# A change to a kernel

A Trainium2 kernel in Tile. Each change is traced through the code before it is run; then its result is given, and at the end why.

## The inputs

From the reference program:

~~~python
D_MODEL = 2048
BATCH = 1
SEQ = 256
DEPTH = 2
C_A = 512
H_B = 16
HEAD_DIM = 64
C_B = H_B * HEAD_DIM
C_C = 512
POOL_WINDOWS = (2, 4, 8, 16)
N_POOL_GROUPS = len(POOL_WINDOWS)
C_G = C_C // N_POOL_GROUPS
MIX_WIDTH = C_A + C_B + C_C
IN_WIDTH = 2 * C_A + 3 * C_B + C_C
CONV_WIDTH = 31
CONV_HALF = CONV_WIDTH // 2
DILATED_PATTERNS = ((128, 1), (512, 4), (2048, 16))
ATTN_BLOCK = 64
ROT_DIM = HEAD_DIM // 4
ROPE_THETA = 500000.0
FFN_HIDDEN = int(math.ceil((8 * D_MODEL / 3) / 256) * 256)
EPS = 1e-6
NEG = -1e30
kernel_name = "hybrid_conv_dilatedattn_pool_encoder"
_drawn_inputs = setup_inputs
def setup_inputs(seed: int = 0) -> dict:
    key = jax.random.key(seed)
    ks = jax.random.split(key, 20)
    f32 = jnp.float32
    def nrm(k, shape, scale):
        return jax.random.normal(k, shape, f32) * scale
    def gain(k, shape):
        return 1.0 + 0.05 * jax.random.normal(k, shape, f32)
    return {
        "x": jax.random.normal(ks[0], (BATCH, SEQ, D_MODEL), f32),
        "w_in": nrm(ks[1], (DEPTH, D_MODEL, IN_WIDTH), D_MODEL ** -0.5),
        "conv_w": nrm(ks[2], (DEPTH, CONV_WIDTH, C_A), CONV_WIDTH ** -0.5),
        "conv_b": nrm(ks[3], (DEPTH, C_A), 0.02),
        "conv_ln_g": gain(ks[4], (DEPTH, C_A)),
        "conv_ln_b": nrm(ks[5], (DEPTH, C_A), 0.02),
        "pool_w": nrm(ks[6], (DEPTH, N_POOL_GROUPS, C_G, C_G), C_G ** -0.5),
        "pool_scale": gain(ks[7], (DEPTH, C_C)),
        "g_mix": gain(ks[8], (DEPTH, MIX_WIDTH)),
        "w_out": nrm(ks[9], (DEPTH, MIX_WIDTH, D_MODEL), MIX_WIDTH ** -0.5),
        "g_pre_mix": gain(ks[10], (DEPTH, D_MODEL)),
        "g_post_mix": gain(ks[11], (DEPTH, D_MODEL)),
        "g_pre_ffn": gain(ks[12], (DEPTH, D_MODEL)),
        "g_post_ffn": gain(ks[13], (DEPTH, D_MODEL)),
        "w_gate": nrm(ks[14], (DEPTH, D_MODEL, FFN_HIDDEN), D_MODEL ** -0.5),
        "w_up": nrm(ks[15], (DEPTH, D_MODEL, FFN_HIDDEN), D_MODEL ** -0.5),
        "w_down": nrm(ks[16], (DEPTH, FFN_HIDDEN, D_MODEL), FFN_HIDDEN ** -0.5),
    }
def setup_inputs(seed=0):
    import zlib
    import numpy as np
    out = dict(_drawn_inputs(seed))
    spreads = {}
    factors = {'conv_ln_b': 4.083}
    for name, (base, spread) in spreads.items():
        noise = np.random.default_rng([zlib.crc32(name.encode()), seed]).standard_normal(out[name].shape)
        drawn = base * np.exp(spread * noise) if base else spread * noise
        out[name] = __import__('jax').numpy.asarray(drawn.astype(out[name].dtype))
    for name, factor in factors.items():
        out[name] = (out[name] * factor).astype(out[name].dtype)
    return out
~~~

## The kernel

This version passes the check below.

~~~python
from contextlib import ExitStack
import concourse.bass as bass
import concourse.tile as tile
from concourse import mybir
from concourse._compat import with_exitstack
F32 = mybir.dt.float32
F32R = mybir.dt.float32r
AF = mybir.ActivationFunctionType
ALU = mybir.AluOpType
AX = mybir.AxisListType
P = 128
S = 256
NT = S // P
D = 2048
KD = D // P
DEPTH = 2
C_A = 512
C_B = 1024
HALF_B = C_B // 2
HD = 64
ROT = 16
NHH = HALF_B // HD
FFN = 5632
CW = 31
CPAD = CW // 2
EPS = 1e-6
NB = 512
WIN_POOL = (2, 4, 8, 16)
LAG = 4
AHEAD = 3
RING = 8
RAW = 5
WARM = 3
@with_exitstack
def hybrid_encoder_kernel(
    ctx: ExitStack,
    tc: tile.TileContext,
    x, w_in, conv_w, conv_b, conv_ln_g, conv_ln_b, pool_w, pool_scale, g_mix,
    w_out, g_pre_mix, g_post_mix, g_pre_ffn, g_post_ffn, w_gate, w_up, w_down,
    c_ident, c_mask, c_rope, c_pool, out,
):
    nc = tc.nc
    ctx.enter_context(tc.manual_schedule())
    cst = ctx.enter_context(tc.tile_pool(name="cst", bufs=1))
    xp = ctx.enter_context(tc.tile_pool(name="xp", bufs=1))
    s4 = ctx.enter_context(tc.tile_pool(name="s4", bufs=22))
    s2 = ctx.enter_context(tc.tile_pool(name="s2", bufs=4))
    sm = ctx.enter_context(tc.tile_pool(name="sm", bufs=4))
    rawp = ctx.enter_context(tc.tile_pool(name="rawp", bufs=RAW))
    hlp = ctx.enter_context(tc.tile_pool(name="hlp", bufs=RING))
    acc0 = ctx.enter_context(tc.tile_pool(name="acc0", bufs=2, space=bass.MemoryType.PSUM))
    acc1 = ctx.enter_context(tc.tile_pool(name="acc1", bufs=2, space=bass.MemoryType.PSUM))
    trp = ctx.enter_context(tc.tile_pool(name="trp", bufs=2, space=bass.MemoryType.PSUM))
    scp = ctx.enter_context(tc.tile_pool(name="scp", bufs=1, space=bass.MemoryType.PSUM))
    pop = ctx.enter_context(tc.tile_pool(name="pop", bufs=1, space=bass.MemoryType.PSUM))
    accp = (acc0, acc1)
    class Job:
        def __init__(self, w, c0, kts, stat, done):
            self.w, self.c0, self.kts, self.stat, self.done = w, c0, kts, stat, done
            self.ps = [None, None]
    groups = []
    segments = []
    def add_jobs(jobs):
        for job in jobs:
            n = len(job.kts)
            for i in range(0, n, 2):
                groups.append((job, i))
    raw_t = {}
    hl_t = {}
    ptr = {"dma": 0, "prep": 0}
    def emit_dma(g):
        job, i = groups[g]
        k0 = job.kts[i][0]
        assert job.kts[i + 1][0] == k0 + 1
        t = rawp.tile([P, 2, NB], F32, tag="raw", name="raw")
        nc.sync.dma_start(
            t,
            job.w[k0 * P : (k0 + 2) * P, job.c0 : job.c0 + NB].rearrange(
                "(k p) n -> p k n", p=P
            ),
        )
        raw_t[g] = t
    def emit_prep(g):
        raw = raw_t.pop(g)
        hl = hlp.tile([P, 2, 2, NB], F32R, tag="hl", name="hl")
        if g == 0:
            nc.vector.tensor_copy(hl[:, 0], raw)
        else:
            nc.scalar.activation(hl[:, 0], raw, AF.Copy)
        nc.vector.tensor_tensor(hl[:, 1], raw, hl[:, 0].bitcast(F32), ALU.subtract)
        hl_t[g] = hl
    def pump(limit, tail):
        while ptr["prep"] < min(limit, len(groups)) and ptr["prep"] < tail + RING:
            while ptr["dma"] < min(ptr["prep"] + RAW, len(groups)):
                emit_dma(ptr["dma"])
                ptr["dma"] += 1
            emit_prep(ptr["prep"])
            ptr["prep"] += 1
    def emit_mm(g, t):
        job, i = groups[g]
        n = len(job.kts)
        if i == 0:
            job.ps[t] = accp[t].tile([P, NB], F32, tag=f"acc{t}", name=f"acc{t}")
        ps = job.ps[t]
        hl = hl_t[g]
        for j in range(2):
            xh, xl = job.stat(t, job.kts[i + j][1])
            first = i + j == 0
            last = i + j == n - 1
            nc.tensor.matmul(ps, xh, hl[:, 0, j], start=first, stop=False)
            nc.tensor.matmul(ps, xh, hl[:, 1, j], start=False, stop=False)
            nc.tensor.matmul(ps, xl, hl[:, 0, j], start=False, stop=last)
        if t == 1:
            hl_t.pop(g)
        if i + 2 >= n:
            job.ps[t] = None
            job.done(t, ps)
    tasks = []
    clock = {"step": 0}
    def spawn(gen, delay=0):
        tasks.append([clock["step"] + delay, gen])
    def run_tasks():
        i = 0
        while i < len(tasks):
            due, gen = tasks[i]
            if due <= clock["step"]:
                try:
                    w = next(gen)
                    tasks[i][0] = clock["step"] + (w or 1)
                except StopIteration:
                    tasks.pop(i)
                    continue
            i += 1
        clock["step"] += 1
    def rsqrt_mean(ss, n, cols, name):
        tot = ss
        if cols > 1:
            tot = sm.tile([P, 1], F32, tag="tot", name="tot")
            nc.vector.tensor_reduce(tot, ss, AX.X, ALU.add)
        ms = sm.tile([P, 1], F32, tag="ms", name="ms")
        nc.gpsimd.tensor_scalar(ms, tot, 1.0 / n, EPS, ALU.mult, ALU.add)
        rs = sm.tile([P, 1], F32, tag=name, name=name)
        nc.gpsimd.tensor_tensor(rs, ms, half_neg, ALU.pow)
        return rs
    def sumsq(dst, src):
        junk = s2.tile([P, NB], mybir.dt.bfloat16, tag="junk", name="junk", bufs=1)
        nc.scalar.activation(junk, src, AF.Square, accum_out=dst)
    def transpose4(srcs, dst, gcol):
        pst = trp.tile([P, 4, P], F32, tag="tr", name="tr")
        for j in range(4):
            nc.tensor.transpose(pst[:, j], srcs[j], ident)
        if gcol is None:
            nc.scalar.activation(dst[:, 0], pst, AF.Copy)
            nc.vector.tensor_tensor(dst[:, 1], pst, dst[:, 0].bitcast(F32), ALU.subtract)
        else:
            for j in range(4):
                g = gT[:, gcol + j : gcol + j + 1]
                nc.scalar.activation(dst[:, 0, j], pst[:, j], AF.Copy, scale=g)
            for j in range(4):
                g = gT[:, gcol + j : gcol + j + 1]
                nc.vector.scalar_tensor_tensor(
                    dst[:, 1, j], pst[:, j], g, dst[:, 0, j].bitcast(F32),
                    ALU.mult, ALU.subtract,
                )
    def blocks4(ap):
        return [ap[:, j * P : (j + 1) * P] for j in range(4)]
    def hl_tile(name):
        return s4.tile([P, 2, 4, P], F32R, tag="s4", name=name)
    def buf4(name, shape=(P, NT, NB)):
        return s4.tile(list(shape), F32, tag="s4", name=name)
    xT = {}
    yT = {}
    fT = {}
    rs_in = {}
    def stat_of(store):
        def stat(t, k):
            tl = store[t, k // 4]
            return tl[:, 0, k % 4], tl[:, 1, k % 4]
        return stat
    def xT_first(t, b):
        d = hl_tile("xT")
        transpose4(blocks4(xt[t, b]), d, 4 * b)
        xT[t, b] = d
    outs = {}
    oss = {}
    gpost = {}
    gpre = {}
    xg = {}
    def load_gain(src, l, dst):
        for h in range(2):
            g = s4.tile([P, 2, NB], F32, tag="s4", name="gain")
            nc.sync.dma_start(
                g, src[l, h * 1024 : (h + 1) * 1024].rearrange("(a n) -> a n", a=2)
                .partition_broadcast(P)
            )
            dst[h] = g
    def out_chunk_final(t, n):
        o = outs[n][:, t]
        if n == 0:
            oss[t] = sm.tile([P, 4], F32, tag=f"oss{t}", name="oss")
        sumsq(oss[t][:, n : n + 1], o)
        if n < 3:
            gain_chunk(t, n)
    def gain_chunk(t, n, eng=nc.gpsimd):
        o = outs[n][:, t]
        eng.tensor_tensor(o, o, gpost[n // 2][:, n % 2], ALU.mult)
    rs_post = {}
    def residual_scale(t):
        rs_post[t] = rsqrt_mean(oss[t], D, 4, f"rsp{t}")
    def x_update(t, n):
        nc.vector.scalar_tensor_tensor(
            xt[t, n], outs[n][:, t], rs_post[t], xt[t, n], ALU.mult, ALU.add
        )
    def x_gain(t, n, eng):
        g = s2.tile([P, NB], F32, tag="s2", name="xg")
        eng.tensor_tensor(g, xt[t, n], gpre[n // 2][:, n % 2], ALU.mult)
        xg[t, n] = g
    def x_store(t, n):
        nc.sync.dma_start(
            out[0, t * P : (t + 1) * P, n * NB : (n + 1) * NB], xt[t, n]
        )
    def xT_next(t, n):
        d = hl_tile("xT")
        transpose4(blocks4(xg.pop((t, n))), d, None)
        xT[t, n] = d
    ssx = {}
    def pre_sumsq(t, ns):
        if 0 in ns:
            ssx[t] = sm.tile([P, 4], F32, tag="ssx", name="ssx")
        for n in ns:
            sumsq(ssx[t][:, n : n + 1], xt[t, n])
    def pre_scale(t):
        ss = ssx[t]
        rs_in[t] = rsqrt_mean(ss, D, 4, f"rsin{t}")
    def mixer_jobs(l):
        st = {}
        bc = {}
        def load_layer():
            lnp = s4.tile([P, 2, NB], F32, tag="s4", name="lnp")
            nc.sync.dma_start(lnp[:, 0], conv_ln_g[l].partition_broadcast(P))
            nc.sync.dma_start(lnp[:, 1], conv_ln_b[l].partition_broadcast(P))
            pq = s4.tile([P, 2, NB], F32, tag="s4", name="pq")
            psc = pq[:, 0]
            nc.sync.dma_start(psc, pool_scale[l].partition_broadcast(P))
            pw = pq[:, 1].rearrange("p (g d) -> p g d", g=4)
            nc.sync.dma_start(pw, pool_w[l].rearrange("g c d -> c g d"))
            pm = []
            for t in range(NT):
                m = s4.tile([P, 4, S], F32, tag="s4", name="pm")
                nc.sync.dma_start(m, c_pool[:, t * P : (t + 1) * P].rearrange("g p s -> p g s"))
                pm.append(m)
            bc.update(lnp=lnp, psc=psc, pw=pw, pm=pm)
        def gate_done(t, ps):
            if t == 0:
                st["sig"] = buf4("sig")
            nc.scalar.activation(st["sig"][:, t], ps, AF.Sigmoid, scale=rs_in[t])
        def a_done(t, ps):
            if t == 0:
                st["h"] = buf4("h")
                st["hT"] = buf4("hT", (P, 4, S))
            nc.vector.scalar_tensor_tensor(
                st["h"][:, t], ps, rs_in[t], st["sig"][:, t], ALU.mult, ALU.mult
            )
            spawn(a_transpose(t), 2)
        def a_transpose(t):
            pst = trp.tile([P, 4, P], F32, tag="tr", name="tr")
            for j in range(4):
                nc.tensor.transpose(pst[:, j], st["h"][:, t, j * P : (j + 1) * P], ident)
            nc.scalar.activation(
                st["hT"][:, :, t * P : (t + 1) * P], pst, AF.Copy
            )
            if t == NT - 1:
                spawn(conv_task(), 1)
            return
            yield
        def conv_task():
            acc = buf4("cacc", (P, 4, S))
            n = 0
            for k in [CPAD] + [k for k in range(CW) if k != CPAD]:
                lo, hi = max(0, CPAD - k), min(S, S + CPAD - k)
                for c in range(4):
                    w = cwT[:, c, l * CW + k : l * CW + k + 1]
                    src = st["hT"][:, c, lo + k - CPAD : hi + k - CPAD]
                    if k == CPAD:
                        b = gT[:, G_CB + l * 4 + c : G_CB + l * 4 + c + 1]
                        nc.vector.tensor_scalar(acc[:, c], src, w, b, ALU.mult, ALU.add)
                    else:
                        nc.vector.scalar_tensor_tensor(
                            acc[:, c, lo:hi], src, w, acc[:, c, lo:hi], ALU.mult, ALU.add
                        )
                    n += 1
                    if n % 7 in (0, 3):
                        yield
            yA = buf4("yA")
            st["yA"] = yA
            for t in range(NT):
                yield 2
                pst = trp.tile([P, 4, P], F32, tag="tr", name="tr")
                for c in range(4):
                    nc.tensor.transpose(pst[:, c], acc[:, c, t * P : (t + 1) * P], ident)
                yield
                bs = sm.tile([P, 6], F32, tag="bs", name="bs")
                nc.vector.bn_stats(bs, pst.rearrange("p a b -> p (a b)"))
                mv = sm.tile([P, 2], F32, tag="mv", name="mv")
                nc.vector.bn_aggr(mv, bs)
                ve = sm.tile([P, 1], F32, tag="ve", name="ve")
                nc.gpsimd.tensor_scalar(ve, mv[:, 1:2], EPS, None, ALU.add)
                rstd = sm.tile([P, 1], F32, tag="rstd", name="rstd")
                nc.gpsimd.tensor_tensor(rstd, ve, half_neg, ALU.pow)
                yield
                y = yA[:, t]
                nc.vector.tensor_scalar(
                    y, pst.rearrange("p a b -> p (a b)"), mv[:, 0:1], rstd,
                    ALU.subtract, ALU.mult,
                )
                nc.gpsimd.tensor_tensor(y, y, bc["lnp"][:, 0], ALU.mult)
                nc.gpsimd.tensor_tensor(y, y, bc["lnp"][:, 1], ALU.add)
            yield 1
            for t in range(NT):
                nc.scalar.activation(yA[:, t], yA[:, t], AF.Silu)
            for t in range(NT):
                y = yA[:, t]
                ss = sm.tile([P, 1], F32, tag="ssA", name="ssA")
                sumsq(ss, y)
                rs = rsqrt_mean(ss, C_A, 1, "rsA")
                yield
                nc.scalar.activation(y, y, AF.Copy, scale=rs)
                yield
                d = hl_tile("yTA")
                transpose4(blocks4(y), d, G_MX + l * KD)
                yT[t, 0] = d
        def pool_done(t, ps):
            if t == 0:
                st["u"] = buf4("u")
            nc.scalar.activation(st["u"][:, t], ps, AF.Copy, scale=rs_in[t])
            if t == NT - 1:
                spawn(pool_task(), 2)
        def pool_task():
            pT = buf4("pT", (P, 4, S))
            for hf in range(2):
                pst = trp.tile([P, 2, S], F32, tag="tr", name="tr")
                for gi in range(2):
                    g = 2 * hf + gi
                    for t in range(NT):
                        nc.tensor.matmul(
                            pst[:, gi], st["u"][:, t, g * P : (g + 1) * P],
                            bc["pm"][t][:, g], start=t == 0, stop=t == NT - 1,
                        )
                nc.scalar.activation(pT[:, 2 * hf : 2 * hf + 2], pst, AF.Copy)
                yield
            yC = buf4("yC")
            yield
            for t in range(NT):
                pst = trp.tile([P, 4, P], F32, tag="tr", name="tr")
                for g in range(4):
                    nc.tensor.matmul(
                        pst[:, g], pT[:, g, t * P : (t + 1) * P], bc["pw"][:, g],
                        start=True, stop=True,
                    )
                y = yC[:, t]
                nc.vector.tensor_tensor(
                    y, pst.rearrange("p a b -> p (a b)"), bc["psc"], ALU.mult
                )
                ss = sm.tile([P, 1], F32, tag="ssC", name="ssC")
                sumsq(ss, y)
                rs = rsqrt_mean(ss, C_A, 1, "rsC")
                yield 2
                nc.scalar.activation(y, y, AF.Copy, scale=rs)
                yield
                d = hl_tile("yTC")
                transpose4(blocks4(y), d, G_MX + l * KD + 12)
                yT[t, 3] = d
        ysq = {}
        def qk_done(which, hf):
            def done(t, ps):
                if t == 0:
                    st[which, hf] = buf4(which)
                    st[which + "T", hf] = [
                        s4.tile([P, 4, S], F32R, tag="s4", name=which + "T") for _ in range(2)
                    ]
                z = st[which, hf][:, t]
                nc.scalar.activation(z, ps, AF.Copy, scale=rs_in[t])
                zr = z.rearrange("p (h e) -> p h e", e=HD)[:, :, :ROT]
                tab = sm.tile([P, 2, NHH, ROT], F32, tag="rtmp", name="rtmp", bufs=1)
                for c in range(2):
                    cb = rope[:, t, c].unsqueeze(1).to_broadcast([P, NHH, ROT])
                    nc.gpsimd.tensor_tensor(tab[:, c], zr, cb, ALU.mult)
                hr = ROT // 2
                nc.gpsimd.tensor_tensor(
                    zr[:, :, :hr], tab[:, 0, :, :hr], tab[:, 1, :, hr:], ALU.subtract
                )
                nc.gpsimd.tensor_tensor(
                    zr[:, :, hr:], tab[:, 0, :, hr:], tab[:, 1, :, :hr], ALU.add
                )
                spawn(qk_transpose(which, hf, t), 3)
            return done
        def qk_transpose(which, hf, t):
            pst = trp.tile([P, 4, P], F32, tag="tr", name="tr")
            for j in range(4):
                nc.tensor.transpose(
                    pst[:, j], st[which, hf][:, t, j * P : (j + 1) * P], ident
                )
            hi, lo = (a[:, :, t * P : (t + 1) * P] for a in st[which + "T", hf])
            nc.scalar.activation(hi, pst, AF.Copy)
            nc.vector.tensor_tensor(lo, pst, hi.bitcast(F32), ALU.subtract)
            return
            yield
        def v_done(hf):
            def done(t, ps):
                if t == 0:
                    st["v", hf] = buf4("v")
                nc.scalar.activation(st["v", hf][:, t], ps, AF.Copy, scale=rs_in[t])
            return done
        def head_task(hf, h):
            qT, kT, v = st["qT", hf], st["kT", hf], st["v", hf]
            pr, r0 = h // 2, (h % 2) * HD
            if h == 0:
                st["yB", hf] = buf4("yB")
            if h % 4 == 0:
                st["den", hf, h // 4] = sm.tile([P, NT, 4], F32, tag="den", name="den")
            den = st["den", hf, h // 4]
            sc = scp.tile([P, NT, S], F32, tag="sc", name="sc")
            pt = s2.tile([P, NT, S], F32, tag="s2", name="pt")
            mx = sm.tile([P, NT], F32, tag="mx", name="mx")
            for t in range(NT):
                for i, (a, b) in enumerate(((0, 0), (0, 1), (1, 0))):
                    nc.tensor.matmul(
                        sc[:, t], qT[a][r0 : r0 + HD, pr, t * P : (t + 1) * P],
                        kT[b][r0 : r0 + HD, pr], start=i == 0, stop=i == 2,
                    )
            for t in range(NT):
                nc.vector.tensor_tensor_reduce(
                    pt[:, t], sc[:, t], mask[:, t], 1.0, -3.0e38, ALU.add, ALU.max,
                    accum_out=mx[:, t : t + 1],
                )
            nmx = sm.tile([P, NT], F32, tag="nmx", name="nmx")
            nc.gpsimd.tensor_scalar(nmx, mx, -(HD ** -0.5), None, ALU.mult)
            yield
            for t in range(NT):
                nc.scalar.activation(
                    pt[:, t], pt[:, t], AF.Exp, bias=nmx[:, t : t + 1], scale=HD ** -0.5,
                    accum_out=den[:, t, h % 4 : h % 4 + 1],
                )
            yield
            pst = trp.tile([P, NT, S], F32, tag="tr", name="tr")
            for kt in range(NT):
                for t in range(NT):
                    nc.tensor.transpose(
                        pst[:, kt, t * P : (t + 1) * P], pt[:, t, kt * P : (kt + 1) * P], ident
                    )
            pT = s2.tile([P, NT, S], F32, tag="s2", name="pT")
            nc.scalar.activation(pT, pst, AF.Copy)
            yield 2
            if h % 4 == 0:
                st["po", hf] = pop.tile([P, NT, 4, HD], F32, tag="po", name="po")
            po = st["po", hf]
            for t in range(NT):
                for kt in range(NT):
                    nc.tensor.matmul(
                        po[:, t, h % 4], pT[:, kt, t * P : (t + 1) * P],
                        v[:, kt, h * HD : (h + 1) * HD], start=kt == 0, stop=kt == NT - 1,
                    )
            if h % 4 == 3:
                q4 = h // 4
                rden = sm.tile([P, NT, 4], F32, tag="rden", name="rden")
                nc.vector.reciprocal(rden, den)
                for t in range(NT):
                    nc.vector.tensor_tensor(
                        st["yB", hf][:, t, q4 * 256 : (q4 + 1) * 256].rearrange(
                            "p (h e) -> p h e", e=HD
                        ),
                        po[:, t],
                        rden[:, t].unsqueeze(2).to_broadcast([P, 4, HD]),
                        ALU.mult,
                    )
                if q4 == 1:
                    spawn(yB_task(hf), 2)
        def yB_task(hf):
            for t in range(NT):
                if hf == 0:
                    ysq[t] = sm.tile([P, 2], F32, tag=f"ysq{t}", name="ysq")
                y = st["yB", hf][:, t]
                sumsq(ysq[t][:, hf : hf + 1], y)
                d = hl_tile("yTB")
                transpose4(blocks4(y), d, G_MX + l * KD + 4 + 4 * hf)
                yT[t, 1 + hf] = d
                if hf == 1:
                    rs_b[t] = rsqrt_mean(ysq[t], C_B, 2, f"rsB{t}")
                yield
        rs_b = {}
        def attn_task(hf, pace):
            for h in range(NHH):
                spawn(head_task(hf, h))
                yield pace[h % len(pace)]
        def v_last(hf, pace):
            base = v_done(hf)
            def done(t, ps):
                base(t, ps)
                if t == NT - 1:
                    spawn(attn_task(hf, pace), 1)
            return done
        def k_last(hf, pace):
            base = qk_done("k", hf)
            def done(t, ps):
                base(t, ps)
                if t == NT - 1:
                    spawn(attn_task(hf, pace), 5)
            return done
        kin = [(k, k) for k in range(KD)]
        sx = stat_of(xT)
        q0, k0, v0, p0 = 1024, 2048, 3072, 4096
        wl = w_in[l]
        jobs = [
            Job(wl, C_A, kin, sx, gate_done),
            Job(wl, 0, kin, sx, a_done),
            Job(wl, p0, kin, sx, pool_done),
            Job(wl, q0, kin, sx, qk_done("q", 0)),
            Job(wl, k0, kin, sx, qk_done("k", 0)),
            Job(wl, v0, kin, sx, v_last(0, (2,))),
            Job(wl, q0 + HALF_B, kin, sx, qk_done("q", 1)),
            Job(wl, k0 + HALF_B, kin, sx, k_last(1, (1, 2))),
            Job(wl, v0 + HALF_B, kin, sx, v_done(1)),
        ]
        sy = stat_of(yT)
        def ac_done(n):
            def done(t, ps):
                if t == 0:
                    outs[n] = buf4("out")
                nc.scalar.activation(outs[n][:, t], ps, AF.Copy)
            return done
        def b_done(n):
            def done(t, ps):
                o = outs[n][:, t]
                nc.vector.scalar_tensor_tensor(o, ps, rs_b[t], o, ALU.mult, ALU.add)
                out_chunk_final(t, n)
            return done
        ac = [(k, k) for k in (12, 13, 14, 15, 0, 1, 2, 3)]
        bb = [(k, k) for k in range(4, 12)]
        for n in range(4):
            jobs.append(Job(w_out[l], n * NB, ac, sy, ac_done(n)))
        for n in range(4):
            jobs.append(Job(w_out[l], n * NB, bb, sy, b_done(n)))
        return jobs, load_layer
    def ffn_jobs(l):
        sx = stat_of(xT)
        kin = [(k, k) for k in range(KD)]
        sg = {}
        jobs = []
        parts = ((0, 1, 2, 3), (4, 5, 6, 7), (8, 9, 10))
        def gate_done(t, ps):
            sg[t] = s2.tile([P, NB], F32, tag="s2", name="sg")
            nc.scalar.activation(sg[t], ps, AF.Silu, scale=rs_in[t])
        def up_done(c):
            def done(t, ps):
                f = sg.pop(t)
                nc.vector.scalar_tensor_tensor(f, ps, rs_in[t], f, ALU.mult, ALU.mult)
                def tr():
                    d = hl_tile("fT")
                    transpose4(blocks4(f), d, None)
                    fT[t, c] = d
                    return
                    yield
                spawn(tr(), 1)
            return done
        def stat_f(c0):
            def stat(t, k):
                tl = fT[t, c0 + k // 4]
                return tl[:, 0, k % 4], tl[:, 1, k % 4]
            return stat
        def down_done(pi, n):
            def done(t, ps):
                if pi == 0 and t == 0:
                    outs[n] = buf4("out")
                o = outs[n][:, t]
                if pi == 0:
                    nc.scalar.activation(o, ps, AF.Copy)
                else:
                    nc.vector.tensor_tensor(o, ps, o, ALU.add)
                if pi == len(parts) - 1:
                    out_chunk_final(t, n)
            return done
        for pi, cs in enumerate(parts):
            for c in cs:
                jobs.append(Job(w_gate[l], c * NB, kin, sx, gate_done))
                jobs.append(Job(w_up[l], c * NB, kin, sx, up_done(c)))
            kts = [(cs[0] * 4 + k, k) for k in range(4 * len(cs))]
            for n in range(4):
                jobs.append(Job(w_down[l], n * NB, kts, stat_f(cs[0]), down_done(pi, n)))
        return jobs
    seg_info = []
    for l in range(DEPTH):
        jobs, load_layer = mixer_jobs(l)
        a = len(groups)
        add_jobs(jobs)
        seg_info.append(
            (a, len(groups), load_layer, (g_post_mix, l), (g_pre_ffn, l))
        )
        a = len(groups)
        add_jobs(ffn_jobs(l))
        nxt = (g_pre_mix, l + 1) if l + 1 < DEPTH else None
        seg_info.append((a, len(groups), None, (g_post_ffn, l), nxt))
    warm = s2.tile([P, NB], F32, tag="s2", name="warm")
    nc.vector.memset(warm, 0.0)
    tbl = cst.tile([P, 1], F32, name="tbl")
    nc.gpsimd.memset(tbl, 0.0)
    nc.scalar.activation(tbl, tbl, AF.Sigmoid)
    wps = scp.tile([P, NB], F32, tag="sc", name="wps")
    for i in range(WARM):
        nc.tensor.matmul(wps, warm[:, :P], warm, start=True, stop=True)
    half_neg = cst.tile([P, 1], F32, name="half_neg")
    nc.gpsimd.memset(half_neg, -0.5)
    xt = {}
    for t in range(NT):
        for n in range(4):
            xt[t, n] = xp.tile([P, NB], F32, tag=f"x{t}{n}", name=f"x{t}{n}")
    def load_x(t, n):
        nc.sync.dma_start(
            xt[t, n], x[0, t * P : (t + 1) * P, n * NB : (n + 1) * NB]
        )
    ident = cst.tile([P, P], F32, name="ident")
    g0row = s2.tile([P, P], F32, tag="s2", name="g0row")
    nc.sync.dma_start(ident, c_ident)
    nc.scalar.dma_start(g0row[:KD], g_pre_mix[0].rearrange("(k p) -> k p", p=P))
    for n in range(4):
        for t in range(NT):
            load_x(t, n)
            g = 2 * n + t
            if g < RAW:
                emit_dma(g)
    ptr["dma"] = RAW
    G_MX, G_CB, NG = KD, KD + DEPTH * KD, KD + DEPTH * KD + DEPTH * 4
    gT = cst.tile([P, NG], F32, name="gT")
    cwT = cst.tile([P, 4, DEPTH * CW], F32, name="cwT")
    mask = cst.tile([P, NT, S], F32, name="mask")
    rope = cst.tile([P, NT, 2, ROT], F32, name="rope")
    def setup_gains():
        pst = trp.tile([P, 4, P], F32, tag="tr", name="tr")
        nc.tensor.transpose(pst[:, 0, :KD], g0row[:KD], ident[:KD, :KD])
        nc.vector.tensor_copy(gT[:, :KD], pst[:, 0, :KD])
    rows = {}
    def load_setup():
        grow = s2.tile([P, P], F32, tag="s2", name="grow")
        cwrow = s2.tile([P, C_A], F32, tag="s2", name="cwrow")
        nc.sync.dma_start(grow[: DEPTH * KD], g_mix.rearrange("l (k p) -> (l k) p", p=P))
        nc.sync.dma_start(
            grow[DEPTH * KD : DEPTH * (KD + 4)], conv_b.rearrange("l (k p) -> (l k) p", p=P)
        )
        nc.sync.dma_start(cwrow[: DEPTH * CW], conv_w.rearrange("l k c -> (l k) c"))
        nc.sync.dma_start(rope, c_rope.rearrange("(t p) c r -> p t c r", p=P))
        nc.sync.dma_start(mask, c_mask.rearrange("(t p) k -> p t k", p=P))
        rows.update(grow=grow, cwrow=cwrow)
    def setup_rest():
        grow = rows["grow"]
        m = DEPTH * (KD + 4)
        pst = trp.tile([P, 4, P], F32, tag="tr", name="tr")
        nc.tensor.transpose(pst[:, 0, :m], grow[:m], ident[:m, :m])
        nc.vector.tensor_copy(gT[:, KD:NG], pst[:, 0, :m])
    def setup_conv():
        cwrow = rows["cwrow"]
        pst = trp.tile([P, 4, P], F32, tag="tr", name="tr")
        n = DEPTH * CW
        for c in range(4):
            nc.tensor.transpose(pst[:, c, :n], cwrow[:n, c * P : (c + 1) * P], ident[:n, :n])
        nc.vector.tensor_copy(cwT, pst[:, :, :n])
    setup_gains()
    for si, (g0, g1, load_layer, post, pre) in enumerate(seg_info):
        n = g1 - g0
        first_seg = si == 0
        last_seg = si == len(seg_info) - 1
        p1 = g0
        if first_seg:
            pump(g0 + 1, g0)
            xT_first(0, 0)
            xT_first(1, 0)
            pump(g0 + 2, g0)
        for s in range(n + LAG):
            t0 = g0 + s
            t1 = t0 - (1 if first_seg and s < 12 else LAG)
            if 7 <= s < n - 1:
                pump(t0 + 1 + AHEAD, p1)
            if s == n - 22:
                load_gain(*post, gpost)
                if pre is not None:
                    load_gain(*pre, gpre)
            if not last_seg and s == n + LAG - 1:
                xT_next(0, 0)
            if s < n:
                emit_mm(t0, 0)
            if s == n - 1:
                residual_scale(0)
            while p1 < g1 and p1 <= t1:
                emit_mm(p1, 1)
                p1 += 1
            if s == n - 1:
                if last_seg:
                    gain_chunk(0, 3, nc.vector)
                    for c in range(4):
                        x_update(0, c)
                        x_store(0, c)
                else:
                    gain_chunk(0, 3)
                    x_update(0, 0)
                    x_gain(0, 0, nc.vector)
                    x_update(0, 1)
                    x_gain(0, 1, nc.gpsimd)
                    x_update(0, 2)
                    x_gain(0, 2, nc.gpsimd)
                    pump(g1 + AHEAD, p1)
            if s == n + LAG - 1:
                if last_seg:
                    gain_chunk(1, 3, nc.vector)
                    residual_scale(1)
                    o = outs[2][:, 1]
                    nc.scalar.activation(o, o, AF.Copy, scale=rs_post[1])
                    nc.gpsimd.tensor_tensor(xt[1, 2], o, xt[1, 2], ALU.add)
                    for c in (0, 1, 3):
                        x_update(1, c)
                        x_store(1, c)
                    x_store(1, 2)
                else:
                    residual_scale(1)
                    x_update(0, 3)
                    gain_chunk(1, 3)
                    xT_next(0, 1)
            if first_seg:
                if s < 6:
                    xT_first(s % 2, s // 2 + 1)
                    pump(t0 + 3, p1)
                if s == 6:
                    pump(t0 + 4, p1)
                if s == 1:
                    load_setup()
                if s == 8:
                    setup_rest()
                if s == 10:
                    setup_conv()
                if s == 6:
                    pre_sumsq(0, range(4))
                    pre_scale(0)
                if s == 7:
                    pre_sumsq(1, range(4))
                    pre_scale(1)
            else:
                if s == 0:
                    x_update(1, 0)
                    x_gain(1, 0, nc.gpsimd)
                    x_gain(0, 3, nc.gpsimd)
                    pump(t0 + 4, p1)
                    xT_next(0, 2)
                if s == 1:
                    x_update(1, 1)
                    x_gain(1, 1, nc.gpsimd)
                    pump(t0 + 4, p1)
                if s == 2:
                    xT_next(1, 0)
                    x_update(1, 2)
                    x_gain(1, 2, nc.gpsimd)
                if s == 3:
                    xT_next(0, 3)
                    pump(t0 + 3, p1)
                    x_update(1, 3)
                    x_gain(1, 3, nc.gpsimd)
                if s in (4, 5, 6):
                    xT_next(1, s - 3)
                    pump(t0 + 3, p1)
                if s in (5, 6):
                    pre_sumsq(0, (2 * s - 10, 2 * s - 9))
                if s == 6:
                    pre_scale(0)
                if s in (8, 9):
                    pre_sumsq(1, (2 * s - 16, 2 * s - 15))
                if s == 9:
                    pre_scale(1)
            if load_layer is not None and s == 8:
                load_layer()
            run_tasks()
    assert not tasks
_INS = ["x", "w_in", "conv_w", "conv_b", "conv_ln_g", "conv_ln_b", "pool_w", "pool_scale",
        "g_mix", "w_out", "g_pre_mix", "g_post_mix", "g_pre_ffn", "g_post_ffn", "w_gate",
        "w_up", "w_down"]
_OUTS = [((1, 256, 2048), "float32")]
def _constants():
    import numpy as np
    ident = np.eye(P, dtype=np.float32)
    pos = np.arange(S)
    d = pos[None, :] - pos[:, None]
    cnt = (np.abs(d) <= 64).astype(np.int64) + (d % 4 == 0) + (d % 16 == 0)
    mask = np.where(cnt > 0, 8.0 * np.log(np.maximum(cnt, 1)), -1e30).astype(np.float32)
    half = ROT // 2
    inv = np.float32(500000.0) ** (-np.arange(0, ROT, 2, dtype=np.float32) / np.float32(ROT))
    ang = (pos.astype(np.float32)[:, None] * inv.astype(np.float32)[None, :]).astype(np.float32)
    rope = np.zeros((S, 2, ROT), np.float32)
    for i, f in enumerate((np.cos, np.sin)):
        rope[:, i, :half] = f(ang)
        rope[:, i, half:] = f(ang)
    pool = np.zeros((4, S, S), np.float32)
    for g, win in enumerate(WIN_POOL):
        for q in range(S):
            lo, hi = max(q - win // 2, 0), min(q + win - win // 2, S)
            pool[g, lo:hi, q] = 1.0 / (hi - lo)
            pool[g, q, q] -= 1.0
    return {"c_ident": ident, "c_mask": mask, "c_rope": rope, "c_pool": pool}
def kernel(**inputs):
    import numpy as _np
    import concourse.bacc as _bacc
    import concourse.tile as _tile
    from concourse import mybir as _mybir
    from concourse.bass_utils import run_bass_kernel_spmd as _run
    nc = _bacc.Bacc("TRN2", target_bir_lowering=False, num_devices=1)
    arrays, args = {}, []
    feeds = [(name, inputs[name]) for name in _INS] + list(_constants().items())
    for name, value in feeds:
        a = _np.ascontiguousarray(value)
        arrays[f"in_{name}_dram"] = a
        args.append(nc.dram_tensor(f"in_{name}_dram", a.shape, _mybir.dt.from_np(a.dtype), kind="ExternalInput").ap())
    for i, (shape, dtype) in enumerate(_OUTS):
        dt = _mybir.dt.from_np(_np.dtype(dtype))
        args.append(nc.dram_tensor(f"out_{i}_dram", shape, dt, kind="ExternalOutput").ap())
    with _tile.TileContext(nc) as tc:
        hybrid_encoder_kernel(tc, *args)
    r = _run(nc, [arrays], core_ids=[0])
    return r.results[0]["out_0_dram"]
~~~

## The check

Each version is built for the chip and then run in the instruction-level simulator with its race detector on. The run must end, and the outputs must be finite and agree with the reference within bounds. A version can fail by a data race, a semaphore race, a deadlock, NaN or inf, wrong values, a read of memory that it has not written, or a refusal by the build. The simulator fills memory that was never written with NaN and refuses most reads of bytes that still belong to an earlier tile. Tile gives a tile its slot at its first write; tiles of one tag take their slots in the order in which the code first writes them, while other ready work may be reordered; a deadlock over slots is found when the kernel is built.

## Change 1, to the kernel above

~~~diff
--- before.py
+++ after.py
@@ -43,8 +43,8 @@
     ctx.enter_context(tc.manual_schedule())
     cst = ctx.enter_context(tc.tile_pool(name="cst", bufs=1))
     xp = ctx.enter_context(tc.tile_pool(name="xp", bufs=1))
-    s4 = ctx.enter_context(tc.tile_pool(name="s4", bufs=22))
-    s2 = ctx.enter_context(tc.tile_pool(name="s2", bufs=4))
+    s4 = ctx.enter_context(tc.tile_pool(name="s4", bufs=19))
+    s2 = ctx.enter_context(tc.tile_pool(name="s2", bufs=8))
     sm = ctx.enter_context(tc.tile_pool(name="sm", bufs=4))
     rawp = ctx.enter_context(tc.tile_pool(name="rawp", bufs=RAW))
     hlp = ctx.enter_context(tc.tile_pool(name="hlp", bufs=RING))
@@ -170,6 +170,7 @@
         return s4.tile(list(shape), F32, tag="s4", name=name)
     xT = {}
     yT = {}
+    yB = {}
     fT = {}
     rs_in = {}
     def stat_of(store):
@@ -370,7 +371,6 @@
                 d = hl_tile("yTC")
                 transpose4(blocks4(y), d, G_MX + l * KD + 12)
                 yT[t, 3] = d
-        ysq = {}
         def qk_done(which, hf):
             def done(t, ps):
                 if t == 0:
@@ -408,20 +408,22 @@
         def v_done(hf):
             def done(t, ps):
                 if t == 0:
-                    st["v", hf] = buf4("v")
-                nc.scalar.activation(st["v", hf][:, t], ps, AF.Copy, scale=rs_in[t])
+                    st["v", hf] = [
+                        s4.tile([P, NT, NB], F32R, tag="s4", name="v") for _ in range(2)
+                    ]
+                hi, lo = (a[:, t] for a in st["v", hf])
+                nc.scalar.activation(hi, ps, AF.Copy, scale=rs_in[t])
+                nc.vector.scalar_tensor_tensor(
+                    lo, ps, rs_in[t], hi.bitcast(F32), ALU.mult, ALU.subtract
+                )
             return done
         def head_task(hf, h):
             qT, kT, v = st["qT", hf], st["kT", hf], st["v", hf]
             pr, r0 = h // 2, (h % 2) * HD
-            if h == 0:
-                st["yB", hf] = buf4("yB")
-            if h % 4 == 0:
-                st["den", hf, h // 4] = sm.tile([P, NT, 4], F32, tag="den", name="den")
-            den = st["den", hf, h // 4]
             sc = scp.tile([P, NT, S], F32, tag="sc", name="sc")
             pt = s2.tile([P, NT, S], F32, tag="s2", name="pt")
             mx = sm.tile([P, NT], F32, tag="mx", name="mx")
+            den = sm.tile([P, NT], F32, tag="den", name="den")
             for t in range(NT):
                 for i, (a, b) in enumerate(((0, 0), (0, 1), (1, 0))):
                     nc.tensor.matmul(
@@ -439,8 +441,14 @@
             for t in range(NT):
                 nc.scalar.activation(
                     pt[:, t], pt[:, t], AF.Exp, bias=nmx[:, t : t + 1], scale=HD ** -0.5,
-                    accum_out=den[:, t, h % 4 : h % 4 + 1],
-                )
+                    accum_out=den[:, t : t + 1],
+                )
+            yield
+            rden = sm.tile([P, NT], F32, tag="rden", name="rden")
+            nc.vector.reciprocal(rden, den)
+            nc.gpsimd.tensor_tensor(
+                pt, pt, rden.unsqueeze(2).to_broadcast([P, NT, S]), ALU.mult
+            )
             yield
             pst = trp.tile([P, NT, S], F32, tag="tr", name="tr")
             for kt in range(NT):
@@ -448,45 +456,58 @@
                     nc.tensor.transpose(
                         pst[:, kt, t * P : (t + 1) * P], pt[:, t, kt * P : (kt + 1) * P], ident
                     )
-            pT = s2.tile([P, NT, S], F32, tag="s2", name="pT")
-            nc.scalar.activation(pT, pst, AF.Copy)
+            pT = [s2.tile([P, NT, S], F32R, tag="s2", name="pT") for _ in range(2)]
+            nc.scalar.activation(pT[0], pst, AF.Copy)
+            nc.vector.tensor_tensor(pT[1], pst, pT[0].bitcast(F32), ALU.subtract)
             yield 2
-            if h % 4 == 0:
-                st["po", hf] = pop.tile([P, NT, 4, HD], F32, tag="po", name="po")
+            if h % 2 == 0:
+                st["po", hf] = pop.tile([P, 2, S], F32, tag="po", name="po")
             po = st["po", hf]
-            for t in range(NT):
-                for kt in range(NT):
+            n = 0
+            for kt in range(NT):
+                for a, b in ((0, 0), (0, 1), (1, 0)):
                     nc.tensor.matmul(
-                        po[:, t, h % 4], pT[:, kt, t * P : (t + 1) * P],
-                        v[:, kt, h * HD : (h + 1) * HD], start=kt == 0, stop=kt == NT - 1,
+                        po[:, h % 2], v[a][:, kt, pr * P : (pr + 1) * P], pT[b][:, kt],
+                        start=n == 0, stop=n == 5,
                     )
-            if h % 4 == 3:
-                q4 = h // 4
-                rden = sm.tile([P, NT, 4], F32, tag="rden", name="rden")
-                nc.vector.reciprocal(rden, den)
+                    n += 1
+            if h % 2 == 0:
+                return
+            if pr == 0:
+                yB[hf] = [s4.tile([P, 4, S], F32R, tag="s4", name="yB") for _ in range(2)]
+            hi, lo = yB[hf]
+            col = G_MX + l * KD + 4 + 4 * hf + pr
+            sq = sqp[0] if (hf, pr) == (0, 0) else sqp[1]
+            rows = [slice(e * HD, (e + 1) * HD) for e in range(2)]
+            for e, r in enumerate(rows):
+                nc.scalar.activation(
+                    hi[r, pr], po[r, e], AF.Copy, scale=gT[r, col : col + 1]
+                )
+            for e, r in enumerate(rows):
+                nc.scalar.activation(sq[r], po[r, e], AF.Square)
+            for e, r in enumerate(rows):
+                nc.vector.scalar_tensor_tensor(
+                    lo[r, pr], po[r, e], gT[r, col : col + 1], hi[r, pr].bitcast(F32),
+                    ALU.mult, ALU.subtract,
+                )
+            if sq is sqp[1]:
+                nc.gpsimd.tensor_tensor(sqp[0], sqp[0], sq, ALU.add)
+            if hf == 1 and pr == 3:
+                yield 2
+                ssb = scp.tile([P, NT], F32, tag="sc", name="ssb")
                 for t in range(NT):
-                    nc.vector.tensor_tensor(
-                        st["yB", hf][:, t, q4 * 256 : (q4 + 1) * 256].rearrange(
-                            "p (h e) -> p h e", e=HD
-                        ),
-                        po[:, t],
-                        rden[:, t].unsqueeze(2).to_broadcast([P, 4, HD]),
-                        ALU.mult,
+                    nc.tensor.matmul(
+                        ssb[:, t : t + 1], sqp[0][:, t * P : (t + 1) * P], ones,
+                        start=True, stop=True,
                     )
-                if q4 == 1:
-                    spawn(yB_task(hf), 2)
-        def yB_task(hf):
-            for t in range(NT):
-                if hf == 0:
-                    ysq[t] = sm.tile([P, 2], F32, tag=f"ysq{t}", name="ysq")
-                y = st["yB", hf][:, t]
-                sumsq(ysq[t][:, hf : hf + 1], y)
-                d = hl_tile("yTB")
-                transpose4(blocks4(y), d, G_MX + l * KD + 4 + 4 * hf)
-                yT[t, 1 + hf] = d
-                if hf == 1:
-                    rs_b[t] = rsqrt_mean(ysq[t], C_B, 2, f"rsB{t}")
-                yield
+                ms = sm.tile([P, NT], F32, tag="msb", name="msb")
+                nc.vector.tensor_scalar(ms, ssb, 1.0 / C_B, EPS, ALU.mult, ALU.add)
+                rs = sm.tile([P, NT], F32, tag="rsb", name="rsb")
+                nc.gpsimd.tensor_tensor(
+                    rs, ms, half_neg.to_broadcast([P, NT]), ALU.pow
+                )
+                for t in range(NT):
+                    rs_b[t] = rs[:, t : t + 1]
         rs_b = {}
         def attn_task(hf, pace):
             for h in range(NHH):
@@ -521,7 +542,12 @@
             Job(wl, k0 + HALF_B, kin, sx, k_last(1, (1, 2))),
             Job(wl, v0 + HALF_B, kin, sx, v_done(1)),
         ]
-        sy = stat_of(yT)
+        def sy(t, k):
+            if 4 <= k < 12:
+                hi, lo = (a[:, k % 4, t * P : (t + 1) * P] for a in yB[k // 4 - 1])
+                return hi, lo
+            tl = yT[t, k // 4]
+            return tl[:, 0, k % 4], tl[:, 1, k % 4]
         def ac_done(n):
             def done(t, ps):
                 if t == 0:
@@ -609,6 +635,9 @@
         nc.tensor.matmul(wps, warm[:, :P], warm, start=True, stop=True)
     half_neg = cst.tile([P, 1], F32, name="half_neg")
     nc.gpsimd.memset(half_neg, -0.5)
+    ones = cst.tile([P, 1], F32, name="ones")
+    nc.gpsimd.memset(ones, 1.0)
+    sqp = [cst.tile([P, S], F32, name=f"sq{i}") for i in range(2)]
     xt = {}
     for t in range(NT):
         for n in range(4):
~~~

### Trace

1. The hunks in order:
- Pools: `s4` goes from 22 to 19 slots of 4 KiB, `s2` from 4 to 8 of 2 KiB.
- New dict `yB`; `ysq` removed.
- `v_done`: one F32 `v` tile becomes two F32R `s4` tiles, hi and lo.
- `head_task` start: `yB` buffer gone, `den` per head as [P, 2].
- After Exp: one more `yield`, a reciprocal and a gpsimd multiply on `pt`.
- `pT` becomes two F32R `s2` tiles; `po` becomes [P, 2, S], written transposed.
- Odd heads write `yB[hf]` (two `s4` tiles), `sqp`, and finally `ssb`, `ms`, `rs`; `yB_task` goes.
- `sy` reads `yB` for k = 4..11; `ones` and `sqp` join `cst`.

2. Space. `s4` gives back 3 × 4096 = 12288 bytes per partition, `s2` takes 4 × 2048 = 8192, `sqp` takes 2 × 1024, and `ones` and the small tags little. The sum falls, so no space refusal arises from this diff.

3. PV matmul. The stationary `v[a][:, kt, pr * P : (pr + 1) * P]` is 128 keys by 128 features (both heads); the moving `pT[b][:, kt]` is 128 keys by 256 queries. Both operands are F32R. The output `po[:, h % 2]` is [128, 256]; the tile is 2 × 256 × 4 = 2048 bytes, one bank. Does head 1's `start` spoil head 0? The Trainium skill's PSUM page says first_mm clears bits and not data; head 0's group has stopped by then. Only `po[r, e]` is read: rows 0-63 of half 0, rows 64-127 of half 1. These are the right heads.

4. Normalisation. `pt` is scaled by `rden` before the transpose, so the probabilities are already divided. `pt`, `rden` are SBUF operands, legal for GpSimd. `sqp[0]` is overwritten at (hf, pr) = (0, 0), and the others write `sqp[1]` and add, so each layer starts afresh. The matmul with `ones` sums 128 features per token; 1/C_B is right because all eight pairs were added. `ones` is memset before use, and `ssb` gets both its columns.

5. `sy`. k = 4 gives `yB[0]`, index 0; k = 11 gives `yB[1]`, index 3. The slice is features by tokens, as a stationary needs. The gain column `G_MX + l * KD + 4 + 4 * hf + pr` matches k.

6. Times in a mixer segment. Nine input jobs take 8 steps each (steps 0-71), then eight output jobs of 4 steps. From step 15 on, the t = 1 work trails by 4. `k_last(1)` fires at 67, heads start at 72, 73, 75, 76, 78, 79, 81, 82; the last `po` is at 87 and `rs_b` at 89. The first `b_done(0)` is at 91, and k = 10, 11 are read at 91. All names exist in time. Head 0 of hf 1 reads `st["v", 1]` at 72; it was made at 71.

7. `s2`. A `pt` lives 3 steps and a `pT` pair 2. At the densest point of hf 1 (offset 4) there are two `pT` pairs, and two or three `pt`: at most 7 of 8 slots. This closes.

8. `s4`: do 19 slots suffice? Conv first: `conv_task` starts at step 22 and yields when `n % 7 in (0, 3)`, 17 + 18 = 35 times over 124 operations, so its last read of `hT` is at step 57. `lnp` is read until 65, and `cacc` until 63.
By step 46, code order leaves live: `xT` 8, `lnp` 1, `hT` 1, `cacc` 1, `qT` 2, `kT` 2, `yTC` 2 = 17. At 47, `v_done(0)` writes hi and lo: 19, full.

9. Next first write: `q` of half 1, at step 55, by `nc.scalar.activation(z, ps, AF.Copy, scale=rs_in[t])`. What has been freed since 47? `xT` is needed through step 75; hf 0's `qT` and `kT` until head 7's scores at 66; `v` until 71; `yTC` until the output jobs; `hT` until 57. Nothing: this is a twentieth tile.

10. Can `hT` be freed while ScalarE waits? The final conv reads are at 56 and 57. Step 56 first pumps a group: `nc.scalar.activation(hl[:, 0], raw, AF.Copy)` stands behind the waiting `q` write on ScalarE, whose queue the skill's PSUM page calls strict FIFO. The VectorE subtract of that group needs `hl[:, 0]`, and the conv operations of step 56 stand behind that subtract. In code order the wait closes on itself: `q` needs `hT` freed, conv needs the subtract, the subtract needs ScalarE.

11. Might reordering of ready work rescue it? If conv ran on, `q` would take the slot of `hT`. Then at 58 `qT` wants two slots, at 59 `yB[0]` two more, at 61 `yA`, at 63 `k`. Only `cacc` is close to freeing, but that needs conv's second transpose. `trp` has 2 slots: the `q` transpose holds one awaiting `qT`, and conv's first transpose holds the other awaiting `yA`, itself later in the `s4` order. The heads also need `trp`, so `qT`, `kT` of half 0 stay held. Only running the k job and the start of the later v job of half 1 ahead of the stalled transposes could free any of `xT`. The kernel uses `manual_schedule()`, and whether Tile would go that far is not printed.

12. The code-order peak, for comparison. New: 20 at step 55, 19 after `hT`, 21 at 58, 23 at 59, 24 at 61. Old code, with one `v` and a one-tile `yB` at 62: 19 at 55, 20 at 58, 21 at 61, 22 at 63. The old 22 slots equal that peak exactly; the new need grew while the pool shrank.

13. The FFN segment. In part 1, `outs` 4, `xT` 8 and `fT` 2 × 4 = 8 are live together: 20. `fT[1, 7]` is a twentieth tile too, while `fT` is only released in the fourth down job and `xT` in part 2. So 19 is short there as well, independently of attention.

14. Weighing. The arithmetic, layouts and operand rules close. The riskiest part is the `s4` tag: 19 slots against 24 simultaneously live tiles in code order, with the first cycle at `q` of half 1 in layer 0. A stuck slot is met when the kernel is built, before any value is computed. The one doubt is how freely ready work is moved. The forecast is a deadlock over slots.

Verdict before the run: it deadlocks (chance of passing: 12 in 100).

### Result

The version deadlocked.

~~~text
DeadlockException: Deadlock detected!
Tile q_1567 (needed by I-1570, InstActivation from kernel.py::382) is waiting for a slot of tag 's4' of pool 's4' (bufs=19); all of that tag's slots are held by cacc_718, hT_576, kT_1168, kT_1169, lnp_463, qT_916, qT_917, v_1362, v_1363, xT_148, xT_162, xT_188, xT_220, xT_258, xT_289, xT_320, xT_351, yTC_1045, yTC_1135.
Tile raw_1635 (needed by I-1636, InstDMACopy from kernel.py::76) is waiting for a slot of tag 'raw' (without tag= or offset=, a tile's tag is its name) of pool 'rawp' (bufs=5); all of that tag's slots are held by raw_1461, raw_1496, raw_1519, raw_1556, raw_1597.
If the tiles on a line above must be live at the same time, raise bufs= for their tag or give some of them another tag.
  line 848, in kernel: with _tile.TileContext(nc) as tc:
~~~

## Trying a fix

Step 9 found it: the message's `q_1567` is the twentieth `s4` tile, and its 19 holders are that step's live tiles. `raw_1635`, with five raws held, is the knock-on of step 10. By step 12 the repair must supply 24 slots.

~~~diff
--- before.py
+++ after.py
@@ -29,5 +29,5 @@
 LAG = 4
 AHEAD = 3
-RING = 8
+RING = 6
 RAW = 5
 WARM = 3
@@ -44,6 +44,6 @@
     cst = ctx.enter_context(tc.tile_pool(name="cst", bufs=1))
     xp = ctx.enter_context(tc.tile_pool(name="xp", bufs=1))
-    s4 = ctx.enter_context(tc.tile_pool(name="s4", bufs=19))
-    s2 = ctx.enter_context(tc.tile_pool(name="s2", bufs=8))
+    s4 = ctx.enter_context(tc.tile_pool(name="s4", bufs=24))
+    s2 = ctx.enter_context(tc.tile_pool(name="s2", bufs=7))
     sm = ctx.enter_context(tc.tile_pool(name="sm", bufs=4))
     rawp = ctx.enter_context(tc.tile_pool(name="rawp", bufs=RAW))
~~~

24 slots cover the code-order peak at steps 61 and 63, and the 20 of the FFN segment. `RING = 6` pays 16384 bytes per partition; with 7 `s2` slots the total stays slightly below the passing kernel's. `pump` still prepares each group before its `emit_mm`: its cap reaches `g1` at step n-2, the tightest place. Heads need at most 6 `s2` tiles. The remaining risk is a value fault or race in the new attention code that the deadlock hid. Chance of passing: 86 in 100.

The patched version passed the check.

The patched version passes, not run on a chip. It cures the shortage, giving up two slots of `hl` lookahead and one of `s2`. No hunk was tested alone; `RAW` is another place to find space. Step 8 lists the 19 live tiles, and step 9 shows that none of them is free by step 55. "must supply 24 slots" is too strong: that many serve the unchanged order, and holding the `yTC` transposes back would lower the peak.

## Why change 1 failed

The rule, from the message: a tile's first write waits until a slot of its tag is free. Enough slots for the code-order peak let every write go ahead, as the uses that free a slot stand earlier in the code. Before the change, a peak of 22 met 22 slots. The change made `v` and `yB` pairs, raising that peak, and cut `bufs`.

On a chip. The build stops while the instructions are being ordered, so no program exists and nothing reaches a chip.

The trace in hindsight. The forecast was right. Steps 8 and 9 decided it, and both hold. Step 10's chain agrees with the tiles still held and the stalled `raw` tiles, though the message does not print that chain. Step 11 left open how far reordering could reach; the result settles that it did not rescue the build.

Step 13 places its 20 in the wrong part. In part 1 the fourth `outs` is first written at local step 95, when most `fT` tiles are free, so that part peaks at 19. Part 2 reaches 20 at `fT[1, 7]`: four `outs`, eight `xT`, eight `fT`. Its "`xT` in part 2" is wrong too: part 3's gate and up jobs still read `xT`. This shortage never showed, since the build stopped first; the patched version's 24 slots cover it.

To carry over. When a change makes more tiles of a shared tag live at once, or cuts that tag's `bufs`, list the live tiles step by step in code order. Where they outnumber the slots, check whether the work that frees the next slot stands behind the waiting write, through its data, through another tag's slots or on an engine whose order is fixed, as by `manual_schedule()` here.
